# A change to a kernel

A Trainium2 kernel in raw Bass. Each change is traced through the code before it is run; then its result is given, and at the end why.

## The inputs

From the reference program:

~~~python
D_MODEL = 2048
BATCH = 1
SEQ = 512
DEPTH = 2
DEC_BATCH = 8
DEC_SEQ = 16
PAST_LEN = 128
CHUNK = 64
PLE_DIM = 256
POOL_W = 1024
POOL_WINDOWS = (2, 4, 8, 16)
POOL_GROUPS = len(POOL_WINDOWS)
POOL_GW = POOL_W // POOL_GROUPS
POOL_HIST = max(POOL_WINDOWS) - 1
RET_HEADS = 4
RET_DK = 256
RET_DV = 256
RET_W = RET_HEADS * RET_DV
MIX_W = POOL_W + RET_W
IN_W = 2 * POOL_W + 2 * RET_HEADS * RET_DK + 2 * RET_W
ROPE_BASE = 10000.0
EPS = 1e-6
GN_EPS = 1e-5
kernel_name = 'hymba_pool_retnet_streaming_step'
_drawn_inputs = setup_inputs
def setup_inputs(seed: int = 0) -> dict:
    key = jax.random.key(seed)
    ks = jax.random.split(key, 20)
    f32 = jnp.float32
    nrm = lambda k, s, sc: jax.random.normal(k, s, f32) * sc
    return {
        'x_prompt': nrm(ks[0], (BATCH, SEQ, D_MODEL), 1.0),
        'x_sample': nrm(ks[1], (DEC_BATCH, DEC_SEQ, D_MODEL), 1.0),
        'p_prompt': nrm(ks[2], (DEPTH, BATCH, SEQ, PLE_DIM), 1.0),
        'p_sample': nrm(ks[3], (DEPTH, DEC_BATCH, DEC_SEQ, PLE_DIM), 1.0),
        'state_pool': nrm(ks[4], (DEPTH, DEC_BATCH, POOL_HIST, POOL_W), 1.0),
        'state_ret': nrm(ks[5], (DEPTH, DEC_BATCH, RET_HEADS, RET_DK, RET_DV), 0.1),
        'g_mix': 1.0 + nrm(ks[6], (DEPTH, D_MODEL), 0.02),
        'w_in': nrm(ks[7], (DEPTH, D_MODEL, IN_W), D_MODEL ** -0.5),
        'w_pool': nrm(ks[8], (DEPTH, POOL_GROUPS, POOL_GW, POOL_GW), POOL_GW ** -0.5),
        'pool_scale': 1.0 + nrm(ks[9], (DEPTH, POOL_W), 0.02),
        'g_gn': 1.0 + nrm(ks[10], (DEPTH, RET_W), 0.02),
        'w_out': nrm(ks[11], (DEPTH, MIX_W, D_MODEL), MIX_W ** -0.5),
        'g_ple': 1.0 + nrm(ks[12], (DEPTH, D_MODEL), 0.02),
        'w_pg': nrm(ks[13], (DEPTH, D_MODEL, D_MODEL), D_MODEL ** -0.5),
        'w_ple': nrm(ks[14], (DEPTH, PLE_DIM, D_MODEL), PLE_DIM ** -0.5),
        'g_final': 1.0 + nrm(ks[15], (D_MODEL,), 0.02),
    }
def setup_inputs(seed=0):
    import zlib
    import numpy as np
    out = dict(_drawn_inputs(seed))
    spreads = {}
    factors = {'pool_scale': 6.807, 'g_gn': 6.091, 'g_ple': 8.0, 'g_final': 2.746}
    for name, (base, spread) in spreads.items():
        noise = np.random.default_rng([zlib.crc32(name.encode()), seed]).standard_normal(out[name].shape)
        drawn = base * np.exp(spread * noise) if base else spread * noise
        out[name] = __import__('jax').numpy.asarray(drawn.astype(out[name].dtype))
    for name, factor in factors.items():
        out[name] = (out[name] * factor).astype(out[name].dtype)
    return out
~~~

## The kernel

This version passes the check below. Parts that the changes do not touch are left out, as marked.

~~~python
from contextlib import ExitStack
import concourse.bass as bass
from concourse import mybir
F32 = mybir.dt.float32
F32R = mybir.dt.float32r
ALU = mybir.AluOpType
ACT = mybir.ActivationFunctionType
P = 128
D = 2048
DEPTH = 2
NPT = 4
NP = NPT * P
NT = NPT + 1
TOK = NT * P
SB, SL = 8, 16
HEADS = 4
DH = 256
# ... lines 18 to 21 left out
NW = 512
KT = D // P
# ... lines 24 to 26 left out
G_OUT = D // NW
KINDS = ("uq", "kv", "gt") * HEADS + ("out",) * G_OUT + ("pg",) * G_OUT
G_LAYER = len(KINDS)
# ... lines 30 to 46 left out
def side_units():
# ... lines 48 to 65 left out
    u += [("sum", 2 * DEPTH), ("row", 2 * DEPTH)]
    assert len(set(u)) == len(u)
    return {key: i for i, key in enumerate(u)}
EMPTIED = emptied()
UNIT = side_units()
def ready(*key):
    return UNIT[key] + 1
def freed(*key):
    return UNIT[key] + 3
def count(q, t):
    return EMPTIED[q, t][1]
# ... lines 77 to 81 left out
C_VP = C_D2 + NT
# ... lines 83 to 85 left out
PC = (0, KT, 2 * KT)
PC_LAYER = 3 * KT
PC_FIN = DEPTH * PC_LAYER
STREAMS = (0, 4, 2, 6, 1, 5, 3, 7)
BLOCK = 2 * SL
STACK = 3 * SL
STACK_BASE = 64
# ... lines 93 to 99 stand in the diff
    with ExitStack() as ctx:
        def sb(name, shape, dt=F32):
            return ctx.enter_context(nc.sbuf_tensor(name, shape, dt))
        def shared(first, second):
            with nc.sbuf_tensor(*first) as one_tensor:
                pass
# ... lines 106 to 108 left out
        def sem(name):
            return ctx.enter_context(nc.semaphore(name))
        HT = sb("HT", [P, KT, NP])
        HS = sb("HS", [P, D])
        Ahi = sb("Ahi", [P, KT, TOK], F32R)
        Alo = sb("Alo", [P, KT, TOK], F32R)
        raw = sb("raw", [P, 2, 2, NW])
# ... lines 116 to 122 left out
        vd = sb("vd", [P, 2, DH])
        XF, X = shared(("XF", [P, 4, NW], F32), ("X", [P, 4, NW], F32R))
        qTm = sb("qTm", [P, 2, SB * BLOCK])
# ... lines 126 to 129 left out
        rstd_row = sb("rstd_row", [P, NP])
        stage, XK = shared(("stage", [P, 2, NW], F32), ("XK", [P, SB // 2, DH], F32R))
        ident = sb("ident", [P, P])
        ones = sb("ones", [P, P])
        par = sb("par", [P, PC_FIN + KT])
        primer = sb("primer", [P, 1])
        ssq = sb("ssq", [P, G_OUT])
# ... lines 137 to 139 left out
        rstd = sb("rstd", [P, NT])
# ... lines 141 to 149 left out
        pooledT, wpool, hist = kT, Sp, vd[:, 1]
        wide = (XF[:, 0:2], XF[:, 2:4])
        pT = XF[:].rearrange("p a n -> p (a n)")[:, 0:2 * TOK].rearrange("p (c n) -> p c n", c=2)
        wple_hi, wple_lo = X[:, 0:2], X[:, 2:4]
        pool_hi, pool_lo, wpool_hi, wpool_lo = X[:, 0:2], X[:, 2:4], XK[:, 0:2], XK[:, 2:4]
        kv_hi, kv_lo = stage[:, 0].bitcast(F32R), stage[:, 1].bitcast(F32R)
        wple = Ss[:, 0:2].rearrange("p a b c -> p (a b c)").rearrange("p (k n) -> p k n", k=2)
# ... lines 157 to 164 stand in the diff
            return HT[:, HEADS * 2 + 2 * h:HEADS * 2 + 2 * h + 2].rearrange("p a n -> p (a n)") \
                .rearrange("p (t c) -> p t c", t=NPT)
# ... lines 167 to 174 stand in the diff
                k = K_PG[2 * p - 4]
                return Ahi[:, k:k + 2, 0:NP], Alo[:, k:k + 2, 0:NP]
            return Whi[:, p % 2], Wlo[:, p % 2]
        def pairs_in(q, s):
            if q == DEPTH * G_LAYER - 1 and s >= 10:
                return {10: (PAIRS - 2,), 11: (PAIRS - 1,)}.get(s, ())
            return (s // 2 + 1,) if s % 2 == 0 else ()
        kv_parts = nc.dram_tensor("kv_parts", [P, 3, NW], F32, kind="Internal").ap()
        zeros = nc.dram_tensor("zeros", [STACK_BASE, SB // 2, DH], F32, kind="Internal").ap()
        hresT = nc.dram_tensor("h_residual_t", [P, KT, NP], F32, kind="Internal").ap()
        hresS = nc.dram_tensor("h_residual_s", [P, D], F32, kind="Internal").ap()
        tables, settled, zeroed = sem("tables"), sem("settled"), sem("zeroed")
        par_in, ident_in, hs_in, rope_in, cs_in = (sem(n) for n in ("par_in", "ident_in", "hs_in", "rope_in", "cs_in"))
        x_in = [sem(f"x_in{c}") for c in range(len(X_GROUPS))]
        w_landed = [sem("w_landed0"), sem("w_landed1")]
        w_hi, w_lo, w_used = sem("w_hi"), sem("w_lo"), sem("w_used")
        xs_first = sem("xs_first")
        w_first, first_w, first_hi, first_lo = (sem(n) for n in ("w_first", "first_w", "first_hi", "first_lo"))
        acc_ready = sem("acc_ready")
        acc_out = {"A": sem("acc_out_a"), "V": sem("acc_out_v")}
        side_ready, side_free = sem("side_ready"), sem("side_free")
        a_hi, a_lo, t_high = sem("a_hi"), sem("a_lo"), sem("t_high")
        sq_done, sq_added, ssq_done = sem("sq_done"), sem("sq_added"), sem("ssq_done")
        ms_done, rstd_done, diag_done = sem("ms_done"), sem("rstd_done"), sem("diag_done")
        cs_scaled, rot_done, q_rot, pooled = sem("cs_scaled"), sem("rot_done"), sem("q_rot"), sem("pooled")
        head_in, upool_out, x_zeroed = sem("head_in"), sem("upool_out"), sem("x_zeroed")
        zeros_out, x_cleared = sem("zeros_out"), sem("x_cleared")
        s_in = [sem(f"s_in{j}") for j in range(4)]
        s_out = [sem(f"s_out{j}") for j in range(4)]
        sp_out = sem("sp_out")
        qtm_in, vd_in = sem("qtm_in"), sem("vd_in")
        kv_split, kv_written, kv_stacked = sem("kv_split"), sem("kv_written"), sem("kv_stacked")
        wpool_high, wpool_low, pool_high, pool_low = (sem(n) for n in ("wpool_high", "wpool_low", "pool_high", "pool_low"))
        os_ready, os_free = sem("os_ready"), sem("os_free")
        gn_in, gn_pow = sem("gn_in"), sem("gn_pow")
        o_norm, silu_done, mix_done, hs_mix = sem("o_norm"), sem("silu_done"), sem("mix_done"), sem("hs_mix")
        hres_out, res_in = sem("hres_out"), sem("res_in")
        p_in, p_high, p_low = sem("p_in"), sem("p_high"), sem("p_low")
        wple_in, wple_high, wple_low = sem("wple_in"), sem("wple_high"), sem("wple_low")
        sig_done, gated, h_new = sem("sig_done"), sem("gated"), sem("h_new")
        ch_pool, ch_rot, ch_gn, ch_gate, ch_ms = (sem(n) for n in ("ch_pool", "ch_rot", "ch_gn", "ch_gate", "ch_ms"))
        gfin_in, gmul_done = sem("gfin_in"), sem("gmul_done")
# ... lines 217 to 224 stand in the diff
        w_ple_v = a["w_ple"].rearrange("l (k p) c -> l p k c", p=P)
        w_pool_v = a["w_pool"].rearrange("l g (k p) c -> l g p k c", p=P)
        st_v = a["state_ret"].rearrange("l b h (k p) c -> l b h p k c", p=P)
        nst_v = a["new_ret_sample"].rearrange("l b h (k p) c -> l b h p k c", p=P)
        nsp_v = a["new_ret_prompt"].rearrange("l b h (k p) c -> l b h p k c", p=P)
        hist_v = a["state_pool"].rearrange("l b j c -> l (b j) c")
# ... lines 231 to 234 left out
        def load_x(e, c):
            k = slice(*X_GROUPS[c])
            e.dma_start(HT[:, k], a["x_t"][:, k, 0:NP]).then_inc(x_in[c], 16)
            e.dma_start(xs[:, k], a["x_t"][:, k, NP:TOK]).then_inc(x_in[c] if c else xs_first, 16)
        def x_group(k):
            return next(c for c, (first, end) in enumerate(X_GROUPS) if first <= k < end)
        @block.sync
        def _(sp):
            def load_pair(m):
                q, p = divmod(m, PAIRS)
                l, n = divmod(q, G_LAYER)
                k = order_of(q)[2 * p]
                for kk in range(2):
                    dst = raw[:, p % 2, kk, :]
# ... lines 249 to 254 left out
                    sp.dma_start(dst, src).then_inc(w_first if m == 0 and kk == 0 else w_landed[p % 2], 16)
                    if m == 0 and kk == 0:
                        sp.dma_start(par[:], a["c_par"]).then_inc(par_in, 16)
                    if m == 0 and kk == 1:
                        load_x(sp, 1)
                        sp.wait_ge(x_in[0], 16)
            load_pair(0)
            for m in range(1, DEPTH * G_LAYER * PAIRS):
# ... lines 263 to 289 stand in the diff
            po.memset(mhalf[:], -0.5).then_inc(zeroed, 1)
            po.memset(qTm[:], 0.0).then_inc(zeroed, 1)
            po.wait_ge(x_in[0], 16)
            load_x(po, 2)
            load_x(po, 3)
# ... lines 295 to 298 left out
            po.dma_start(HS[:], xs_v).then_inc(hs_in, 16)
            po.dma_start(ident[:], a["c_ident"]).then_inc(ident_in, 16)
# ... lines 301 to 303 left out
            def rsqrt(n):
                po.wait_ge(ms_done, n)
                settle(po)
                nc.gpsimd.tensor_tensor(rstd[:], ms[:], mhalf[:], ALU.pow).then_inc(rstd_done, 1)
            for l in range(DEPTH):
                if l:
                    for c in range(G_OUT):
                        po.wait_ge(h_new, H_NEW * (l - 1) + (2 * c + 1 if c < G_OUT - 1 else H_NEW))
                        settle(po)
                        k = slice(4 * c, 4 * c + 4)
                        po.dma_start(hresT[:, k], HT[:, k]).then_inc(hres_out, 16)
                    po.dma_start(hresS, HS[:]).then_inc(hres_out, 16)
# ... lines 316 to 324 left out
                for h in range(HEADS):
# ... lines 326 to 333 left out
                    po.dma_start(hist[0:SB * HIST, :], hist_v[l, :, h * DH:(h + 1) * DH]).then_inc(head_in, 16)
# ... lines 335 to 347 left out
                    po.wait_ge(acc_out["V"], count(q, 1))
                    settle(po)
                    po.dma_start(a["new_pool_prompt_t"][l, h], Z[:, 0:2, NP - HIST:NP]).then_inc(upool_out, 16)
                    po.wait_ge(acc_out["A"], count(q, NPT))
                    settle(po)
                    for b in range(SB):
                        po.dma_start(a["new_pool_sample"][l, b, :, h * DH:(h + 1) * DH],
                                     Z[b * SL + 1:(b + 1) * SL, NPT, 0:DH]).then_inc(upool_out, 16)
# ... lines 356 to 378 left out
                for g in range(G_OUT):
                    if g:
                        po.wait_ge(acc_out["V"], count(l * G_LAYER + Q_OUT + g - 1, NPT))
# ... lines 382 to 384 left out
                    k = slice(4 * g, 4 * g + 4)
# ... lines 386 to 396 left out
            for dst, cols in ((gfin_lo, slice(0, D // 2)), (gfin_hi, slice(D // 2, D))):
                po.dma_start(dst, a["g_final"][cols].partition_broadcast(P)).then_inc(gfin_in, 16)
            po.wait_ge(gfin_in, 32)
            po.wait_ge(ssq_done, 2 * DEPTH * G_OUT + 3)
            settle(po)
            nc.gpsimd.tensor_tensor(HS[:, 0:D // 2], HS[:, 0:D // 2], gfin_lo, ALU.mult).then_inc(gmul_done, 1)
            nc.gpsimd.tensor_tensor(HS[:, D // 2:D - NW], HS[:, D // 2:D - NW], gfin_hi[:, 0:D // 2 - NW], ALU.mult) \
                .then_inc(gmul_done, 1)
            for i, cols in enumerate((slice(0, NPT), slice(NPT, NT))):
                if i == 0:
                    po.wait_ge(side_free, freed("sum", 2 * DEPTH))
                else:
# ... lines 409 to 414 stand in the diff
            po.wait_ge(sp_out, DEPTH * HEADS * 16)
        @block.scalar
        def _(ac):
            def load_table(n, func):
                ac.wait_ge(tables, n)
# ... lines 420 to 422 left out
            def hi(m):
# ... lines 424 to 431 left out
                nc.scalar.activation(w_parts(m)[0], raw[:, p % 2], ACT.Copy).then_inc(w_hi, 1)
            def conv_hi(c, i):
                l, part = divmod(c, 3)
                k = ORDERS[part][i]
                scale = par[:, l * PC_LAYER + PC[part] + k:][:, 0:1]
                if c == 0:
                    ac.wait_ge(x_in[x_group(k)], 32)
                    nc.scalar.activation(Ahi[:, k, NP:TOK], xs[:, k], ACT.Copy, scale=scale)
                else:
                    last_q = l * G_LAYER + (0, Q_OUT, Q_PG)[part] - 1
                    ac.wait_ge(w_used, last_q * PAIRS + order_of(last_q).index(k) // 2 + 3)
                    if part == 0:
                        ac.wait_ge(h_new, H_NEW * (l - 1) + (k // 4 * 2 + 1 if k < 12 else 6 + k - 11))
# ... lines 445 to 448 left out
                    else:
                        ac.wait_ge(acc_out["V"], count(l * G_LAYER + Q_OUT + k // 4, k % 4))
                nc.scalar.activation(Ahi[:, k, 0:NP], HT[:, k], ACT.Copy, scale=scale).then_inc(a_hi, 1)
            def t_hi(l, part, j):
                ac.wait_ge(side_ready, ready("s", l, part, j))
                bank = side[:, UNIT["s", l, part, j] % 2]
                for i, k in enumerate(ORDERS[part][4 * j:4 * j + 4]):
                    col = l * PC_LAYER + PC[part] + k
                    last = nc.scalar.activation(Ahi[:, k, NP:TOK], bank[:, i * P:(i + 1) * P], ACT.Copy,
                                                scale=par[:, col:col + 1])
# ... lines 459 to 464 left out
            def square(nn, k):
# ... lines 466 to 468 left out
                nc.scalar.activation(stage[:, k % 2], HT[:, k], ACT.Square).then_inc(sq_done, 1)
            def square_sample(nn, g):
                ac.wait_ge(sq_added, nn * KT + (4 * g + 3 if nn else KT - 1))
                nc.scalar.activation(stage[:, 0], HS[:, g * NW:(g + 1) * NW], ACT.Square, accum_out=ssq[:, g:g + 1]) \
                    .then_inc(ssq_done, 1)
            def squares(nn, g, s, first):
                if s == first and g:
                    ac.wait_ge(ssq_done, nn * G_OUT + g)
# ... lines 477 to 485 left out
            def empty(q, t, out, func=ACT.Copy, scale=1.0):
                wait_acc(q, t)
                nc.scalar.activation(out, acc[:, t], func, scale=scale).then_inc(acc_out["A"], 1)
            ac.wait_ge(par_in, 16)
            ac.wait_ge(x_in[0], 16)
            nc.scalar.activation(Ahi[:, 0, 0:NP], HT[:, 0], ACT.Copy, scale=par[:, PC[0]:PC[0] + 1]).then_inc(a_hi, 1)
# ... lines 492 to 495 left out
            nc.scalar.activation(Whi[:, 0, 1], raw[:, 0, 1], ACT.Copy).then_inc(w_hi, 1)
            conv_hi(0, 1)
            for l in range(DEPTH):
                def heads_uq(h):
# ... lines 500 to 502 left out
                    elif l:
                        ac.wait_ge(h_new, H_NEW * l)
# ... lines 505 to 509 left out
                def kv_and_gates(h, extra=lambda s: None):
# ... lines 511 to 517 left out
                    def kv_jobs(s):
                        if s == 1:
# ... lines 520 to 522 left out
                            nc.scalar.activation(wpool_hi, wpool[:], ACT.Copy).then_inc(wpool_high, 1)
                        if s == 4:
                            ac.wait_ge(pooled, hh + 1)
                            nc.scalar.activation(pool_hi, pooledT[:, :, 0:NP], ACT.Copy).then_inc(pool_high, 1)
# ... lines 527 to 537 left out
                    ac.wait_ge(side_ready, ready("qs", l, h))
# ... lines 539 to 541 left out
                    def decayed_chunk(c):
                        if c >= 2:
                            ac.wait_ge(side_ready, ready("d", l, h, c - 2))
                        nc.scalar.activation(vd[:, c % 2], Z[:, c, DH:NW], ACT.Copy,
                                             scale=head[:, C_VP:C_VP + 1]).then_inc(vd_in, 1)
                    def split_kv():
# ... lines 548 to 551 left out
                        nc.scalar.activation(kv_hi[:, DH:NW], Z[:, NPT, DH:NW], ACT.Copy).then_inc(kv_split, 1)
# ... lines 553 to 573 left out
                    def gate_jobs(s):
                        if s == 0:
                            ac.wait_ge(head_in, hh * 48 + 48)
                            ac.wait_ge(acc_out["A"], count(q, NPT))
# ... lines 578 to 583 left out
                    for t in range(NPT):
                        ac.wait_ge(acc_out["V"], count(q + 1, t))
                        nc.scalar.activation(Z[:, t], Z[:, t], ACT.Silu).then_inc(silu_done, 1)
                    ac.wait_ge(side_ready, ready("ds", l, h, SB - 1))
                    empty(q + 1, NPT, stage[:, 0], ACT.Silu, rstd[:, NPT:NT])
                def first_jobs(s):
                    if l == 0:
# ... lines 591 to 608 left out
                        if s == 12:
                            ac.wait_ge(hs_in, 16)
                            for g in range(G_OUT):
                                if g:
                                    ac.wait_ge(ssq_done, g)
                                square_sample(0, g)
                    else:
# ... lines 616 to 619 left out
                        if s == 4:
                            ac.wait_ge(gated, l * G_OUT * NT)
# ... lines 622 to 625 left out
                ac.wait_ge(rstd_done, 2 * l + 1)
# ... lines 627 to 639 left out
                def out_jobs(s):
# ... lines 641 to 644 left out
                    if s == 12:
                        ac.wait_ge(p_in, 16 * (l + 1))
                        ac.wait_ge(os_ready, HEADS * (l + 1))
                        nc.scalar.activation(pT_hi[:], pT, ACT.Copy).then_inc(p_high, 1)
                def later_out_jobs(s, g):
                    if s == 3:
                        ac.wait_ge(acc_out["V"], count(l * G_LAYER + Q_OUT + g - 1, NPT))
# ... lines 652 to 663 left out
                def split_wple(g):
                    ac.wait_ge(wple_in, (l * G_OUT + g + 1) * 16)
                    if g:
                        ac.wait_ge(side_ready, ready("ple", l, g - 1, NT - 1))
                    else:
                        ac.wait_ge(p_low, l + 1)
                    nc.scalar.activation(wple_hi, wple, ACT.Copy).then_inc(wple_high, 1)
                def pg_jobs(s):
                    if s < 4:
                        conv_hi(3 * l + 2, 12 + s)
                    for j in {0: (1,), 2: (2,), 5: (3,)}.get(s, ()):
                        t_hi(l, 2, j)
                    if s == 3:
                        ac.wait_ge(acc_out["V"], count(l * G_LAYER + Q_PG - 1, NPT))
# ... lines 678 to 680 left out
                    if s == 15:
                        load_table(2 * l + 2, ACT.Sigmoid)
                def later_pg_jobs(s, g):
                    if s == 0:
                        split_wple(g)
                    if s == 4:
# ... lines 687 to 694 stand in the diff
                    if g == G_OUT - 1 and l + 1 < DEPTH:
                        if 2 <= s < 14:
                            conv_hi(3 * l + 3, s - 2)
                        if s == 13:
                            t_hi(l + 1, 0, 0)
                def gates(g):
                    q, n = l * G_LAYER + Q_PG + g, (l * G_OUT + g) * NT
                    for t in range(NPT):
                        if q == DEPTH * G_LAYER - 1 and t == NPT - 1:
                            left, right = slice(0, NP // 2), slice(NP // 2, NP)
                            ac.wait_ge(half_scaled, 1)
                            nc.scalar.activation(stage[:, 1, left], stage[:, 1, left], ACT.Sigmoid).then_inc(half_sig, 1)
                            ac.wait_ge(acc_out["V"], count(q, t))
                            nc.scalar.activation(stage[:, 1, right], stage[:, 1, right], ACT.Sigmoid).then_inc(sig_done, 1)
                            ac.wait_ge(half_new, 1)
                            nc.scalar.activation(last_sq[t][:, left], HT[:, 12 + t, left], ACT.Square).then_inc(half_sq, 1)
                            ac.wait_ge(h_new, H_NEW * (DEPTH - 1) + 6 + t + 1)
                            nc.scalar.activation(last_sq[t][:, right], HT[:, 12 + t, right], ACT.Square).then_inc(sq_done, 1)
                            return
                        ac.wait_ge(acc_out["V"], count(q, t))
                        nc.scalar.activation(stage[:, t % 2], stage[:, t % 2], ACT.Sigmoid).then_inc(sig_done, 1)
                        if q == DEPTH * G_LAYER - 1:
                            ac.wait_ge(h_new, H_NEW * (DEPTH - 1) + 6 + t + 1)
                            nc.scalar.activation(last_sq[t], HT[:, 12 + t], ACT.Square).then_inc(sq_done, 1)
                    ac.wait_ge(gated, n + 3)
                    empty(q, NPT, stage[:, 0], ACT.Sigmoid, rstd[:, NPT:NT])
                stream(l * G_LAYER + Q_PG, pg_jobs)
                ac.wait_ge(rstd_done, 2 * l + 2)
                gates(0)
# ... lines 724 to 742 stand in the diff
            ac.wait_ge(ys_first, 1)
            ac.dma_start(a["y_sample"].rearrange("b s n -> (b s) n")[:, 0:HALF_S], HS[:, 0:HALF_S]).then_inc(y_out, 16)
        @block.vector
        def _(ve):
            ve.sem_inc(w_lo, 2)
# ... lines 748 to 758 left out
            def lo(m):
# ... lines 760 to 764 left out
                nc.vector.tensor_tensor(wlo, raw[:, p % 2], whi.bitcast(F32), ALU.subtract).then_inc(w_lo, 1)
            def residue(out, whole, k, col, lead):
                return nc.vector.scalar_tensor_tensor(out=out, in0=whole, scalar=par[:, col + k:col + k + 1],
                                                      in1=lead.bitcast(F32), op0=ALU.mult, op1=ALU.subtract)
            def conv_lo(c, i):
# ... lines 770 to 774 left out
                residue(Alo[:, k, 0:NP], HT[:, k], k, col, Ahi[:, k, 0:NP]).then_inc(a_lo, 1)
# ... lines 776 to 787 left out
            def evac(key, write):
                ve.wait_ge(side_ready, ready(*key))
                write(side[:, UNIT[key] % 2]).then_inc(side_free, 1)
# ... lines 791 to 794 left out
            def add_square(nn, k):
                j = nn * KT + k
                ve.wait_ge(sq_done, j + 1)
                if k == 0:
                    nc.vector.tensor_copy(sqacc, stage[:, 0]).then_inc(sq_added, 1)
                else:
                    ve.wait_ge(sq_added, j)
                    nc.vector.tensor_tensor(sqacc, sqacc, stage[:, k % 2], ALU.add).then_inc(sq_added, 1)
            def mean_square(nn):
                evac(("sum", nn), copy(msum[:, 0:NPT]))
                ve.wait_ge(ssq_done, nn * G_OUT + G_OUT)
# ... lines 806 to 810 left out
                nc.vector.tensor_scalar(ms[:], msum[:], 1.0 / D, EPS, ALU.mult, ALU.add).then_inc(ms_done, 1)
            def diagonals(nn):
                ve.wait_ge(rstd_done, nn + 1)
# ... lines 814 to 818 left out
            def rstd_rows(nn):
                evac(("row", nn), copy(rstd_row[:]))
                ve.wait_ge(side_free, freed("row", nn))
            def rotate(n, t, off, q):
                if n:
                    ve.wait_ge(rot_done, n)
                ve.wait_ge(acc_out["A"], count(q, t))
# ... lines 826 to 833 left out
            def scaled(q, t, out):
                ve.wait_ge(acc_ready, q * NPT + t + 1)
                nc.vector.tensor_tensor(out, acc[:, t], rstd_row[:], ALU.mult).then_inc(acc_out["V"], 1)
            ve.wait_ge(w_first, 16)
            nc.vector.tensor_copy(Whi[:, 0, 0], raw[:, 0, 0]).then_inc(first_w, 1)
# ... lines 839 to 842 left out
            residue(Alo[:, 0, 0:NP], HT[:, 0], 0, PC[0], Ahi[:, 0, 0:NP]).then_inc(first_lo, 1)
# ... lines 844 to 849 left out
            for l in range(DEPTH):
                def first_jobs(s):
# ... lines 852 to 872 left out
                    if s == 14:
                        rstd_rows(2 * l)
                        ve.wait_ge(cs_in, 16 * (l + 1))
                        nc.vector.tensor_tensor(cs[:], cs[:], rstd_row[:].unsqueeze(1).to_broadcast([P, 2, NP]),
                                                ALU.mult).then_inc(cs_scaled, 1)
# ... lines 878 to 1071 left out
                def add_residual(g):
                    q = l * G_LAYER + Q_OUT + g
                    ve.wait_ge(res_in, (l * G_OUT + g + 1) * 32)
                    for t in range(NT):
# ... lines 1076 to 1080 left out
                        nc.vector.tensor_tensor(out, acc[:, t], Z[:, t], ALU.add).then_inc(acc_out["V"], 1)
# ... lines 1082 to 1112 left out
                def add_tile(t):
                    ve.wait_ge(gated, ((l + 1) * G_OUT - 1) * NT + t + 1)
                    out = HT[:, 12 + t] if t < NPT else HS[:, D - NW:D]
                    nc.vector.tensor_tensor(out, out, Z[:, t], ALU.add).then_inc(h_new, 1)
                def gated_bank(g, t):
                    if t < NPT:
                        ve.wait_ge(sig_done, (l * G_OUT + g) * NPT + t + 1)
                    else:
                        ve.wait_ge(acc_out["A"], count(l * G_LAYER + Q_PG + g, NPT))
                    nc.vector.tensor_tensor(Z[:, t], stage[:, t % 2], Z[:, t], ALU.mult).then_inc(gated, 1)
                def gate_ple(g):
# ... lines 1124 to 1127 left out
                    if g:
                        ve.wait_ge(ssq_done, (2 * l + 2) * G_OUT + g)
                    else:
                        ve.wait_ge(ssq_done, (2 * l + 2) * G_OUT)
                    if q == DEPTH * G_LAYER - 1:
                        for t in range(NPT - 1):
                            if t >= 2:
                                ve.wait_ge(gated, n * NT + t - 1)
# ... lines 1136 to 1144 left out
                        ve.wait_ge(gated, n * NT + t - 1)
# ... lines 1146 to 1150 left out
                        nc.vector.tensor_tensor(Z[:, t, left], stage[:, 1, left], Z[:, t, left], ALU.mult).then_inc(half_gated, 1)
                        ve.wait_ge(sig_done, n * NPT + t + 1)
                        nc.vector.tensor_tensor(Z[:, t, right], stage[:, 1, right], Z[:, t, right], ALU.mult).then_inc(gated, 1)
# ... lines 1154 to 1156 left out
                        ve.wait_ge(gated, n * NT + t + 1)
                        nc.vector.tensor_tensor(HT[:, 12 + t, right], HT[:, 12 + t, right], Z[:, t, right], ALU.add).then_inc(h_new, 1)
# ... lines 1159 to 1161 left out
                    for t in range(2):
                        gated_tile(t)
                        ve.wait_ge(gated, n * NT + t + 1)
# ... lines 1165 to 1167 left out
                def add_ple(g):
                    ve.wait_ge(gated, (l * G_OUT + g + 1) * NT)
                    tiles, cols = HT[:, 4 * g:4 * g + 4], HS[:, g * NW:(g + 1) * NW]
                    nc.vector.tensor_tensor(tiles, tiles, Z[:, 0:NPT], ALU.add).then_inc(h_new, 1)
                    nc.vector.tensor_tensor(cols, cols, Z[:, NPT], ALU.add).then_inc(h_new, 1)
# ... lines 1173 to 1189 left out
                def later_pg_jobs(s, g):
# ... lines 1191 to 1194 left out
                    if s == 3:
                        ve.wait_ge(h_new, H_NEW * l + 2 * g)
# ... lines 1197 to 1207 left out
                for g in range(1, G_OUT):
                    stream(l * G_LAYER + Q_PG + g, lambda s: later_pg_jobs(s, g))
                    gate_ple(g)
                if l + 1 < DEPTH:
                    for t in range(NT):
                        add_tile(t)
# ... lines 1214 to 1228 stand in the diff
            mean(nc.vector.tensor_tensor(ssq2[:, 1:2], ssq2[:, 0:1], ssq[:, 2:3], ALU.add))
            mean.wait()
# ... lines 1231 to 1242 stand in the diff
            nc.vector.scalar_tensor_tensor(out=HS[:, D - NW:D], in0=HS[:, D - NW:D], scalar=rstd[:, NPT:NT],
                                           in1=gfin_hi[:, D // 2 - NW:D // 2], op0=ALU.mult, op1=ALU.mult) \
# ... lines 1245 to 1250 stand in the diff
            pe.wait_ge(zeroed, 1)
            for _ in range(16):
                nc.tensor.matmul(side[:, 0, 0:P], ones[:], ones[:], start=True, stop=True)
            def mm(out, lhsT, rhs, start=True, stop=True):
                return nc.tensor.matmul(out, lhsT, rhs, start=start, stop=stop)
            def stream(q, jobs=lambda s: None, first_of=None, tail=lambda s: None):
                ks, flipped = order_of(q), KINDS[q % G_LAYER] != "kv"
                def tile(s, t):
                    k = ks[s]
                    p, kk = divmod(s, 2)
                    if s == 0 and q:
                        e, n = EMPTIED[q - 1, t]
                        pe.wait_ge(acc_out[e], n)
                    if q == 0 and s == 0:
                        pe.wait_ge(a_lo, 1)
                    elif first_of and t == 0:
# ... lines 1267 to 1271 left out
                    first, last = s == 0, s == KT - 1
                    if flipped and t < NPT:
                        cols = slice(t * P, (t + 1) * P)
                        mm(acc[:, t], hi[:, cols], Ahi[:, k, 0:NP], first, False)
                        mm(acc[:, t], lo[:, cols], Ahi[:, k, 0:NP], False, False)
                        done = mm(acc[:, t], hi[:, cols], Alo[:, k, 0:NP], False, last)
# ... lines 1278 to 1333 left out
            def unit(*key):
                pe.wait_ge(side_free, UNIT[key] + 1)
                return side[:, UNIT[key] % 2]
            def turn_sample(l, part, j):
# ... lines 1338 to 1340 left out
                last.then_inc(side_ready, 1)
            def sums(nn):
# ... lines 1343 to 1348 left out
                last.then_inc(side_ready, 1)
            def last_sums(i):
                nn = 2 * DEPTH
                if i == 0:
                    pe.wait_ge(sq_added, nn * KT + KT - 2)
                elif i == 1:
                    pe.wait_ge(sq_done, nn * KT + KT - 1)
                else:
                    pe.wait_ge(half_sq, 1)
                bank = unit("sum", nn)
                part = (sqacc, *last_sq[2:])[i]
                for t in range(NPT):
                    if i == 2 and t == 2:
                        pe.wait_ge(sq_done, nn * KT + KT)
                    last = nc.tensor.matmul(bank[:, t:t + 1], part[:, t * P:(t + 1) * P], ones[:, 0:1],
                                            start=(i == 0 and t == 0), stop=(i == 2), skip_group_check=True)
                if i == 2:
                    last.then_inc(side_ready, 1)
            def rows(nn):
                bank = unit("row", nn)
                pe.wait_ge(diag_done, nn + 1)
                mm(bank, ones[:], diag.rearrange("p t n -> p (t n)")).then_inc(side_ready, 1)
            for l in range(DEPTH):
                def first_jobs(s):
                    if l:
                        for j in {0: (1,), 2: (2,), 5: (3,)}.get(s, ()):
                            if j == 3:
                                pe.wait_ge(h_new, H_NEW * l)
# ... lines 1377 to 1392 left out
                def kv_and_gates(h, extra=lambda s: None):
                    hh, q = l * HEADS + h, l * G_LAYER + 3 * h + 1
                    def band():
                        bank = unit("band", l, h)
                        r = SB * HIST
                        for ch in range(2):
                            out, cols = bank[:, ch * P:(ch + 1) * P], slice(ch * P, (ch + 1) * P)
# ... lines 1400 to 1402 left out
                    def pool_map(i):
                        bank = unit("map", l, h, i)
                        for c in range(2):
                            if i < 2:
                                cols = slice(i * P, (i + 1) * P)
# ... lines 1408 to 1443 left out
                    def scores(i, tiles):
# ... lines 1445 to 1449 left out
                        last.then_inc(side_ready, 1)
                    def output(c):
# ... lines 1452 to 1458 left out
                        last.then_inc(side_ready, 1)
                    def update(c):
# ... lines 1461 to 1465 left out
                        last.then_inc(side_ready, 1)
# ... lines 1467 to 1478 left out
                    def stream_update(n):
# ... lines 1480 to 1485 left out
                        mm(bank, XK[0:STACK_ROWS, s, half * P:(half + 1) * P], X[0:STACK_ROWS, s]) \
                            .then_inc(side_ready, 1)
# ... lines 1488 to 1549 left out
                def ple(g, i):
                    bank = unit("ple", l, g, i)
                    for c in range(2):
                        first, last = c == 0, c == 1
                        if i < NPT:
                            cols = slice(i * P, (i + 1) * P)
                            mm(bank, wple_hi[:, c, cols], pT_hi[:, c, 0:NP], first, False)
                            mm(bank, wple_lo[:, c, cols], pT_hi[:, c, 0:NP], False, False)
                            done = mm(bank, wple_hi[:, c, cols], pT_lo[:, c, 0:NP], False, last)
                        else:
                            mm(bank, pT_hi[:, c, NP:TOK], wple_hi[:, c], first, False)
                            mm(bank, pT_hi[:, c, NP:TOK], wple_lo[:, c], False, False)
                            done = mm(bank, pT_lo[:, c, NP:TOK], wple_hi[:, c], False, last)
                    done.then_inc(side_ready, 1)
                def pg_jobs(s):
                    for j in {0: (1,), 2: (2,), 5: (3,)}.get(s, ()):
                        if j == 3:
                            pe.wait_ge(acc_out["V"], count(l * G_LAYER + Q_PG - 1, NPT))
# ... lines 1568 to 1578 left out
                def later_pg_jobs(s, g):
                    if s == 3:
                        pe.wait_ge(wple_low, l * G_OUT + g + 1)
                    if s % 2 and 3 <= s <= 11:
                        ple(g, s // 2 - 1)
                    if g == G_OUT - 1 and l + 1 < DEPTH and s == 13:
# ... lines 1585 to 1623 stand in the diff
    import numpy as np
    n = np.arange(P)
    pos = np.concatenate([np.arange(NP), PAST + np.arange(P) % SL]).astype(np.float32)
    half = DH // 2
    inv = np.float32(1.0) / (np.float32(10000.0) ** (np.arange(half, dtype=np.float32) / np.float32(half)))
    ang = (pos[:, None] * inv[None, :].astype(np.float32)).astype(np.float32).astype(np.float64)
    rope = np.concatenate([np.cos(ang), np.sin(ang)], axis=1).reshape(NT, P, DH).transpose(1, 0, 2)
    cs = np.stack([np.cos(ang[0:NP]).T, np.sin(ang[0:NP]).T], axis=1)
    head = np.zeros((HEADS, P, C_HEAD))
    b, i = n // SL, n % SL
    same = b[:, None] == b[None, :]
    key_scale = DH ** -0.5
    for h in range(HEADS):
# ... lines 1637 to 1644 left out
        t[:, C_GP], t[:, C_GS] = g ** P, g ** SL
        t[:, C_KS] = g ** (SL - 1.0 - i) * key_scale
# ... lines 1647 to 1656 left out
def _layouts(inputs):
    import numpy as np
    def columns(prompt, sample):
        rows = np.concatenate([np.asarray(prompt)[..., 0, :, :],
                               np.asarray(sample).reshape(*sample.shape[:-3], SB * SL, sample.shape[-1])], axis=-2)
        parts = rows.reshape(*rows.shape[:-1], rows.shape[-1] // P, P)
        return np.moveaxis(parts, (-1, -2), (0, -2))
    def scales(*names):
        return np.concatenate([np.asarray(inputs[n]) for n in names], axis=-1).reshape(-1, KT, P)
    x_t = columns(inputs["x_prompt"], inputs["x_sample"])
    p_t = columns(inputs["p_prompt"], inputs["p_sample"])
    layers = np.stack([scales("g_mix"), scales("pool_scale", "g_gn"), scales("g_ple")], axis=1)
    par = np.concatenate([layers.reshape(DEPTH * 3 * KT, P), np.asarray(inputs["g_final"]).reshape(KT, P)], axis=0).T
    return {"x_t": x_t, "p_t": p_t, "c_par": par}
def kernel(**inputs):
    import numpy as _np
# ... lines 1673 to 1677 left out
    for name, value in [(n, inputs[n]) for n in _INS] + list(_layouts(inputs).items()) + list(_tables().items()):
        value = _np.ascontiguousarray(value)
        arrays[f"in_{name}"] = value
        a[name] = nc.dram_tensor(f"in_{name}", value.shape, _mybir.dt.from_np(value.dtype), kind="ExternalInput").ap()
    for name, shape in _OUTS:
        a[name] = nc.dram_tensor(f"out_{name}", shape, F32, kind="ExternalOutput").ap()
# ... lines 1684 to 1690 stand in the diff
~~~

## The check

Each version is built for the chip and then run in the instruction-level simulator with its race detector on. The run must end, and the outputs must be finite and agree with the reference within bounds. A version can fail by a data race, a semaphore race, a deadlock, NaN or inf, wrong values, a read of memory that it has not written, or a refusal by the build. The simulator fills memory that was never written with NaN and refuses most reads of bytes that still belong to an earlier tile.

## Change 1, to the kernel above

~~~diff
--- before.py
+++ after.py
@@ -93,7 +93,7 @@
 STACK_ROWS = STACK_BASE + STACK
 X_GROUPS = ((0, 1), (1, 2), (2, 3), (3, 4), (4, 8), (8, 12), (12, 16))
 H_NEW = 2 * (G_OUT - 1) + NT
-KTOK = 8
+Y_POOL = 3
 HALF_S = (D - NW) // 2
 UPOOL = 16 * (SB + 1)
 def build(nc, a):
@@ -157,8 +157,6 @@
         sqacc = Ss[:, 2].rearrange("p b c -> p (b c)")
         xs = Z[:, 0:NPT].rearrange("p t n -> p (t n)").rearrange("p (k n) -> p k n", k=KT)
         last_sq = (qT[:, 0, 0:NP], qT[:, 1, 0:NP], kT[:, 0, 0:NP], kT[:, 1, 0:NP])
-        y_tok = [m[:].rearrange(s).rearrange("p (t n) -> p t n", t=2)
-                 for m, s in ((raw, "p a b n -> p (a b n)"), (XF, "p a n -> p (a n)"))]
         gfin_lo = cs[:].rearrange("p a n -> p (a n)")
         gfin_hi = rope[:].rearrange("p t n -> p (t n)")[:, 0:D // 2]
         def o_tokens(h):
@@ -167,8 +165,6 @@
         acc = psum("acc", [P, NT, NW])
         side = psum("side", [P, 2, NW])
         osb = psum("osb", [P, NW])
-        def turned_bank(i):
-            return (osb[:], *(acc[:, t] for t in range(NPT)))[i % NT]
         def w_parts(m):
             p = m % PAIRS
             if m // PAIRS == DEPTH * G_LAYER - 1 and 2 <= p < PAIRS - 2:
@@ -217,8 +213,8 @@
         y_done, ys_first, ys_last, y_out = sem("y_done"), sem("ys_first"), sem("ys_last"), sem("y_out")
         half_scaled, half_sig, half_gated, half_new, half_sq = (sem(n) for n in (
             "half_scaled", "half_sig", "half_gated", "half_new", "half_sq"))
-        yv_done, ys_mid = sem("yv_done"), sem("ys_mid")
-        g_done, yt_ready, yt_done = sem("g_done"), sem("yt_ready"), sem("yt_done")
+        ys_mid, g_done, row_twice, row_copied, yp_done = (sem(n) for n in (
+            "ys_mid", "g_done", "row_twice", "row_copied", "yp_done"))
         w_in_v = a["w_in"].rearrange("l (k p) (s c) -> l p k s c", p=P, s=6)
         w_out_v = a["w_out"].rearrange("l (k p) c -> l p k c", p=P)
         w_pg_v = a["w_pg"].rearrange("l (k p) c -> l p k c", p=P)
@@ -263,27 +259,21 @@
                 sp.wait_ge(w_lo, m + 1)
                 load_pair(m)
             ys = a["y_sample"].rearrange("b s n -> (b s) n")
-            for i in range(2):
-                sp.wait_ge(yt_done, i + 1)
-                sp.dma_start(a["y_prompt"][0:P, i * NW:(i + 1) * NW], y_tok[0][:, 0, i * NW:(i + 1) * NW]) \
-                    .then_inc(y_out, 16)
-            for i in range(2):
-                sp.wait_ge(y_done, i + 1)
-                sp.dma_start(a["y_prompt_t"][:, i], HT[:, KTOK + i]).then_inc(y_out, 16)
-            for i in range(1, NPT):
-                k = KTOK + 2 * i
-                sp.wait_ge(y_done, 2 * i + 2)
-                sp.dma_start(a["y_prompt_t"][:, k - KTOK:k - KTOK + 2], HT[:, k:k + 2]).then_inc(y_out, 16)
-            for i, written, n in ((2, yt_done, 3), (3, yt_done, 4), (4, yv_done, 1), (5, yt_done, 5),
-                                  (7, yv_done, 2), (6, yt_done, 6)):
-                t, cols = i // 2, slice(i % 2 * NW, (i % 2 + 1) * NW)
-                sp.wait_ge(written, n)
-                sp.dma_start(a["y_prompt"][t * P:(t + 1) * P, cols], y_tok[t // 2][:, t % 2, cols]).then_inc(y_out, 16)
-            sp.wait_ge(ys_last, 1)
-            sp.dma_start(ys[:, D - NW:D], HS[:, D - NW:D]).then_inc(y_out, 16)
-            sp.wait_ge(ys_mid, 1)
-            sp.dma_start(ys[:, HALF_S:D - NW], HS[:, HALF_S:D - NW]).then_inc(y_out, 16)
-            sp.wait_ge(y_out, 16 * 4 * NPT)
+            stores = 0
+            for first, end, written in ((3, 4, y_done), (4, 5, y_done), (5, 7, y_done), (0, 1, yp_done), (7, 9, y_done),
+                                        (1, 2, yp_done), (9, 11, y_done), (2, 3, yp_done), (11, 13, y_done),
+                                        (D, D, ys_last), (D, D, ys_mid), (13, 15, y_done), (15, 16, y_done)):
+                if written is ys_last:
+                    sp.wait_ge(ys_last, 1)
+                    sp.dma_start(ys[:, D - NW:D], HS[:, D - NW:D]).then_inc(y_out, 16)
+                elif written is ys_mid:
+                    sp.wait_ge(ys_mid, 1)
+                    sp.dma_start(ys[:, HALF_S:D - NW], HS[:, HALF_S:D - NW]).then_inc(y_out, 16)
+                else:
+                    sp.wait_ge(written, end if written is yp_done else end - Y_POOL)
+                    sp.dma_start(a["y_prompt_t"][:, first:end], HT[:, first:end]).then_inc(y_out, 16)
+                stores += 1
+            sp.wait_ge(y_out, 16 * (stores + 1))
         @block.gpsimd
         def _(po):
             po.memset(ones[:], 1.0).then_inc(zeroed, 1)
@@ -409,6 +399,11 @@
                     po.wait_ge(ms_done, 2 * DEPTH + 1)
                 settle(po)
                 nc.gpsimd.tensor_tensor(rstd[:, cols], ms[:, cols], mhalf[:, cols], ALU.pow).then_inc(rstd_done, 1)
+                if i == 0:
+                    po.wait_ge(g_done, Y_POOL)
+                    po.wait_ge(row_copied, 1)
+                    for k in range(Y_POOL):
+                        nc.gpsimd.tensor_tensor(HT[:, k], HT[:, k], rstd_row[:], ALU.mult).then_inc(yp_done, 1)
             po.wait_ge(upool_out, DEPTH * HEADS * UPOOL)
             for j in range(4):
                 po.wait_ge(s_out[j], DEPTH * HEADS * 32)
@@ -687,8 +682,8 @@
                         ac.wait_ge(h_new, H_NEW * l + 2 * g)
                         ac.wait_ge(gated, (l * G_OUT + g) * NT)
                     squares(2 * l + 2, g - 1, s, 4)
-                    if g == G_OUT - 1 and l + 1 == DEPTH and s >= 9:
-                        for k in {9: (0,), 10: (1,), 11: (2,), 12: (3,), 13: (4,), 14: (5,), 15: (6, 7)}[s]:
+                    if g == G_OUT - 1 and l + 1 == DEPTH:
+                        for k in {9: (0,), 10: (1,), 11: (2,)}.get(s, ()):
                             ac.wait_ge(sq_done, 2 * DEPTH * KT + 12)
                             nc.scalar.activation(HT[:, k], HT[:, k], ACT.Copy,
                                                  scale=par[:, PC_FIN + k:PC_FIN + k + 1]).then_inc(g_done, 1)
@@ -724,19 +719,13 @@
                 for g in range(1, G_OUT):
                     stream(l * G_LAYER + Q_PG + g, lambda s: later_pg_jobs(s, g))
                     gates(g)
-            ac.wait_ge(rstd_done, 2 * DEPTH + 1)
-            for i in (0, 1, 2, 3, 5, 6):
-                t, part = divmod(i, 2)
-                ac.wait_ge(yt_ready, i + 1)
-                nc.scalar.activation(y_tok[t // 2][:, t % 2, part * NW:(part + 1) * NW], turned_bank(i), ACT.Copy,
-                                     scale=rstd[:, t:t + 1]).then_inc(yt_done, 1)
-                if i == 1:
-                    ac.wait_ge(gated, DEPTH * G_OUT * NT - 2)
-                    empty(DEPTH * G_LAYER - 1, NPT, stage[:, 0], ACT.Sigmoid, rstd[:, NPT:NT])
-                if i == 3:
-                    ac.wait_ge(h_new, H_NEW * DEPTH)
-                    nc.scalar.activation(vd[:].rearrange("p a b -> p (a b)"), HS[:, D - NW:D], ACT.Square,
-                                         accum_out=ssq[:, 3:4]).then_inc(ssq_done, 1)
+            ac.wait_ge(row_twice, 1)
+            nc.scalar.activation(rstd_row[:], acc[:, 0], ACT.Copy).then_inc(row_copied, 1)
+            ac.wait_ge(gated, DEPTH * G_OUT * NT - 2)
+            empty(DEPTH * G_LAYER - 1, NPT, stage[:, 0], ACT.Sigmoid, rstd[:, NPT:NT])
+            ac.wait_ge(h_new, H_NEW * DEPTH)
+            nc.scalar.activation(vd[:].rearrange("p a b -> p (a b)"), HS[:, D - NW:D], ACT.Square,
+                                 accum_out=ssq[:, 3:4]).then_inc(ssq_done, 1)
             ac.wait_ge(gmul_done, 2)
             ac.wait_ge(rstd_done, 2 * DEPTH + 2)
             nc.scalar.activation(HS[:, 0:HALF_S], HS[:, 0:HALF_S], ACT.Copy, scale=rstd[:, NPT:NT]).then_inc(ys_first, 1)
@@ -1214,15 +1203,13 @@
             evac(("sum", 2 * DEPTH), lambda bank: nc.vector.tensor_scalar(
                 ms[:, 0:NPT], bank[:, 0:NPT], 1.0 / D, EPS, ALU.mult, ALU.add))
             ve.wait_ge(side_ready, ready("row", 2 * DEPTH))
-            for k in range(KTOK, KT):
-                nc.vector.scalar_tensor_tensor(out=HT[:, k], in0=HT[:, k], scalar=par[:, PC_FIN + k:PC_FIN + k + 1],
-                                               in1=side[:, UNIT["row", 2 * DEPTH] % 2], op0=ALU.mult, op1=ALU.mult) \
-                    .then_inc(y_done, 1)
-            def write_turned(i):
-                t, part = divmod(i, 2)
-                ve.wait_ge(yt_ready, i + 1)
-                nc.vector.tensor_scalar(y_tok[t // 2][:, t % 2, part * NW:(part + 1) * NW], turned_bank(i),
-                                        rstd[:, t:t + 1], None, ALU.mult).then_inc(yv_done, 1)
+            def scale_tiles(first, end):
+                for k in range(first, end):
+                    nc.vector.scalar_tensor_tensor(out=HT[:, k], in0=HT[:, k],
+                                                   scalar=par[:, PC_FIN + k:PC_FIN + k + 1],
+                                                   in1=side[:, UNIT["row", 2 * DEPTH] % 2], op0=ALU.mult,
+                                                   op1=ALU.mult).then_inc(y_done, 1)
+            scale_tiles(Y_POOL, 11)
             ve.wait_ge(ssq_done, 2 * DEPTH * G_OUT + 3)
             mean(nc.vector.tensor_tensor(ssq2[:, 0:1], ssq[:, 0:1], ssq[:, 1:2], ALU.add))
             mean.wait()
@@ -1231,12 +1218,12 @@
             mean(nc.vector.tensor_scalar(msum[:, NPT:NT], ssq2[:, 1:2], D * EPS, None, ALU.add))
             gated_bank(G_OUT - 1, NPT)
             add_tile(NPT)
-            write_turned(4)
+            scale_tiles(11, 12)
             mean.wait()
             ve.wait_ge(ssq_done, 2 * DEPTH * G_OUT + G_OUT)
             nc.vector.tensor_scalar(ms[:, NPT:NT], ssq[:, 3:4], msum[:, NPT:NT], 1.0 / D, ALU.add, ALU.mult) \
                 .then_inc(ms_done, 1)
-            write_turned(7)
+            scale_tiles(12, 13)
             ve.wait_ge(gfin_in, 32)
             ve.wait_ge(gmul_done, 2)
             ve.wait_ge(rstd_done, 2 * DEPTH + 2)
@@ -1245,6 +1232,7 @@
                 .then_inc(ys_last, 1)
             nc.vector.tensor_scalar(HS[:, HALF_S:D - NW], HS[:, HALF_S:D - NW], rstd[:, NPT:NT], None, ALU.mult) \
                 .then_inc(ys_mid, 1)
+            scale_tiles(13, KT)
         @block.tensor
         def _(pe):
             pe.sem_inc(w_used, 2)
@@ -1585,39 +1573,22 @@
                         turn_sample(l + 1, 0, 0)
                 for g in range(1, G_OUT if l + 1 < DEPTH else G_OUT - 1):
                     stream(l * G_LAYER + Q_PG + g, lambda s: later_pg_jobs(s, g))
-            def turn_back(i):
-                t, part = divmod(i, 2)
-                bank = turned_bank(i)
-                if i == 0:
-                    pe.wait_ge(g_done, KTOK)
-                elif i < NT:
-                    e, n = EMPTIED[DEPTH * G_LAYER - 1, i - 1]
-                    pe.wait_ge(acc_out[e], n)
-                else:
-                    pe.wait_ge(yt_done, i - NT + 1)
-                for k in range(4):
-                    last = nc.tensor.transpose(bank[:, k * P:(k + 1) * P], HT[:, 4 * part + k, t * P:(t + 1) * P],
-                                               ident[:])
-                last.then_inc(yt_ready, 1)
             def last_rows():
                 bank = unit("row", 2 * DEPTH)
                 pe.wait_ge(rstd_done, 2 * DEPTH + 1)
-                for t in range(NPT):
-                    last = mm(bank[:, t * P:(t + 1) * P], rstd[:, t:t + 1].to_broadcast([P, P]), ident[:])
-                last.then_inc(side_ready, 1)
+                pe.wait_ge(acc_out["V"], count(DEPTH * G_LAYER - 1, 0))
+                for out, written in ((bank, side_ready), (acc[:, 0], row_twice)):
+                    for t in range(NPT):
+                        last = mm(out[:, t * P:(t + 1) * P], rstd[:, t:t + 1].to_broadcast([P, P]), ident[:])
+                    last.then_inc(written, 1)
             def tail_jobs(s):
-                if s == 4:
-                    for i in range(3):
-                        last_sums(i)
-                    turn_back(0)
-                    turn_back(1)
-                if s == 5:
+                for i in {4: (0, 1), 5: (2,)}.get(s, ()):
+                    last_sums(i)
+                if s == 7:
                     last_rows()
             stream(DEPTH * G_LAYER - 1, lambda s: later_pg_jobs(s, G_OUT - 1), tail=tail_jobs)
-            for i in range(2, 2 * NPT):
-                turn_back(i)
 _INS = ["x_sample", "state_pool", "state_ret", "w_in", "w_pool", "w_out", "w_pg", "w_ple", "g_final"]
-_OUTS = [("y_prompt", (NP, KTOK * P)), ("y_prompt_t", (P, KT - KTOK, NP)), ("y_sample", (SB, SL, D)),
+_OUTS = [("y_prompt_t", (P, KT, NP)), ("y_sample", (SB, SL, D)),
          ("new_pool_prompt_t", (DEPTH, HEADS, P, 2, HIST)), ("new_ret_prompt", (DEPTH, 1, HEADS, DH, DH)),
          ("new_pool_sample", (DEPTH, SB, HIST, HEADS * DH)), ("new_ret_sample", (DEPTH, SB, HEADS, DH, DH))]
 def _tables():
@@ -1684,7 +1655,6 @@
     build(nc, a)
     r = _run(nc, [arrays], core_ids=[0])
     out = {name: r.results[0][f"out_{name}"] for name, _ in _OUTS}
-    turned = out.pop("y_prompt_t").transpose(2, 1, 0).reshape(NP, D - KTOK * P)
-    out["y_prompt"] = _np.concatenate([out["y_prompt"], turned], axis=1).reshape(1, NP, D)
+    out["y_prompt_t"] = out["y_prompt_t"].transpose(2, 1, 0).reshape(1, NP, D)
     out["new_pool_prompt_t"] = out["new_pool_prompt_t"].transpose(0, 4, 1, 3, 2).reshape(DEPTH, 1, HIST, HEADS * DH)
     return tuple(out[name] for name, _ in _OUTS if name in out)
~~~

### Trace

1. The hunks, in the order of the diff.
 - `KTOK = 8` becomes `Y_POOL = 3`.
 - `y_tok` (views of `raw` and `XF`) and `turned_bank` (`osb` and `acc`) go.
 - Semaphores `yv_done`, `yt_ready`, `yt_done` go; `row_twice`, `row_copied`, `yp_done` come. The count is unchanged.
 - The SP stores become 13, from HT and HS, into `y_prompt_t`.
 - Pool gains three multiplies of `HT[:, 0..2]` by `rstd_row`.
 - ACT's g_final scaling shrinks from k=0..7 to k=0..2.
 - ACT's tail drops the turned tiles and copies `acc[:, 0]` into `rstd_row`.
 - DVE's final scaling runs k=3..15 through `scale_tiles`, in four calls.
 - PE drops `turn_back`. `last_rows` writes two banks and moves to tail step 7; `last_sums(2)` moves to step 5.
 - `_OUTS` and the host reshape change.

2. SP stores. k=3..15 are scaled by DVE in order, so k carries `y_done` = k-2. The entries wait for `end - Y_POOL`: (3,4) for 1, (4,5) for 2, (5,7) for 4, (7,9) for 6, (9,11) for 8, (11,13) for 10, (13,15) for 12, (15,16) for 13. Each equals the count after its last tile. The pool entries wait for `yp_done` 1, 2, 3. The ranges 0-1, 1-2, 2-3, 3-4, 4-5, 5-7, 7-9, 9-11, 11-13, 13-15, 15-16 cover all 16 tiles once. `stores` ends at 13 and ACT stores one slice, so `16 * (stores + 1)` = 224 is the full `y_out` total. The wait is for the total only, so the order in which DMAs finish cannot meet it early.

3. Who scales what? k=0..2: ACT multiplies by `par[:, PC_FIN + k]` and Pool by `rstd_row`. k=3..15: DVE does both in one `scalar_tensor_tensor`, with the row in the side bank. The calls are (3,11), (11,12), (12,13), (13,16): 8+1+1+3 = 13 tiles, no gap and no tile twice. ACT's dictionary `{9: (0,), 10: (1,), 11: (2,)}` gives `g_done` = 3, which is what Pool awaits.

4. Does DVE overwrite HT tiles that someone still reads? DVE first passes `side_ready` for "row". That comes from PE after `rstd_done` 2*DEPTH+1, from Pool after `side_free` for "sum", after PE's `last_sums(2)`, which waits `sq_done, nn * KT + KT`. All sixteen squares of HT have then finished, right half of tile 15 included. `turn_back`, the other late reader of HT, is removed. ACT's writes to k=0..2 wait `sq_done` 2*DEPTH*KT+12, which covers the squares of k 0..11, themselves behind `h_new`. No open reader is printed.

5. The new matmuls into `acc[:, 0]`. PE waits `acc_out["V"]` for `count(DEPTH * G_LAYER - 1, 0)`, so DVE's read of that bank in `scaled` has finished. The other group being built is the sample tile in `acc[:, 4]`, another bank. The Trainium skill's PSUM page says a starting matmul clears written bits over its bank and the quadrants written, so four starts in `acc[:, 0]` leave `acc[:, 4]` alone. Each of the four covers its own 128 columns and accumulates nothing later. With `rstd[:, t:t+1].to_broadcast([P, P])` stationary and `ident` moving, out[m, n] = rstd[n, t], so every partition gets the row. Both operands are fp32 SBUF, as in the old form. `last.then_inc(written, 1)` sits on the fourth matmul, and the skill's TensorE page has matmuls complete in program order, so `row_twice` covers all four.

6. The split of `last_sums`. i=0,1 now run at step 4 and i=2 at step 5, with sample matmuls between. Can these spoil the sums? They write `acc[:, 4]`, while the sums sit in a side bank; only `i == 0 and t == 0` starts there. `unit("sum", nn)` is called each time and waits for an already satisfied `side_free`. No other side unit is printed between sum and row. If the tail callback did not reach s=7 the row would never come; the lines of `stream` that call it are left out, but the sample tile has KT = 16 steps and 4 and 5 were already in use.

7. ACT overwrites `rstd_row`. Are DVE's reads by `scaled` finished? For the last group each tile goes from `scaled` to a sigmoid, `gated`, `h_new` and a square; `last_sums` waits for the squares, and `row_twice` comes after that through Pool and PE. Tile 3's halves run through `half_sq` and the last `sq_done`. `cs` scaling and row evacuations are earlier still. So the write after read is ordered by semaphores, with no reliance on queue order across engines. Later readers are Pool's three multiplies only, behind `row_copied`.

8. Pool's multiplies. `po.wait_ge(g_done, Y_POOL)` orders ACT's writes to HT; `row_copied` orders the row. Operands are SBUF fp32 [P, 512]; nothing is in PSUM, which the skill forbids to Pool. The three write distinct tiles and read none that another of the three wrote, so the warning that consecutive Pool instructions are no barrier between cores does not bite. Each core serves instructions in turn and completion needs all eight, so `yp_done` 1, 2, 3 means tiles 0, 1, 2. No `settle(po)` stands between these waits and the multiplies, unlike before the pow; its body is left out. The two waits are on the producers' own completion increments.

9. Is there a cycle? Pool issues the first pow before it waits for `row_copied`. PE needs that pow (`rstd_done` 2*DEPTH+1) for the rows, ACT needs the rows, Pool then proceeds. The second pow waits `ms_done` 2*DEPTH+1, from DVE after `ssq_done` +4, from ACT's last sample square, after `empty` of the sample bank, whose matmuls PE resumes after step 7. ACT's `row_twice` stands before that `empty`, but PE reaches `last_rows` without needing it. PE's wait for the pow needs Pool past `gmul_done` work, which needs `gfin_in` and `ssq_done` +3, from earlier ACT jobs. DVE runs `scale_tiles(3, 11)` on the side row and only then `gated_bank`, which needs the sample's `acc_out["A"]`. Every edge points forward.

10. The sample path. ACT waits `gated` 40-2 = 38, when tile 2's read of `stage[:, 0]` is done, then empties into it. `rstd[:, NPT:NT]` is still the old value, because Pool rewrites that column only in trip i=1, behind the square that follows. Pool's trip i=0 writes columns 0:NPT alone. ACT's removed `rstd_done` 2*DEPTH+1 wait guarded turned tiles that no longer exist; the final HS scaling keeps its wait for +2. `ys_last` and `ys_mid` increments are unchanged, so SP's middle stores are met before k=13..15 are scaled.

11. Host side. `y_prompt_t` is (P, KT, NP); `transpose(2, 1, 0).reshape(1, NP, D)` places feature k*128+p, matching HT. It stands first in `_OUTS`, so the returned tuple keeps y_prompt first. The `y_tok` views were aliases, so removing them frees no allocation and needs no space sum.

12. Weighing. No fault is found. The riskiest access is ACT's copy of `acc[:, 0]` over `rstd_row`; it closes by `ac.wait_ge(row_twice, 1)` together with PE's `acc_out["V"]` and `rstd_done` waits. What remains is the unseen `settle` and the unseen part of `stream`. The forecast is a pass.

Verdict before the run: it passes the check (chance of passing: 86 in 100).

### Result

The version passed the check. It also gave the right result on a Trainium2 chip.

## Why change 1 passed

A near version failed with a data race:

~~~text
PsumBankConflict: PSUM bank conflict (core 0): Activation READ(side) and the earlier DVE READ(side) both use PSUM bank 6, partitions 0-31, and nothing orders them: the earlier instruction is DVE instruction #1581 and engine Activation is only synchronized with DVE instructions through #1573.
[cut]
~~~

From that version to this one:

~~~diff
--- before.py
+++ after.py
@@ -214,5 +214,6 @@
         half_scaled, half_sig, half_gated, half_new, half_sq = (sem(n) for n in (
             "half_scaled", "half_sig", "half_gated", "half_new", "half_sq"))
-        ys_mid, g_done, row_copied, yp_done = (sem(n) for n in ("ys_mid", "g_done", "row_copied", "yp_done"))
+        ys_mid, g_done, row_twice, row_copied, yp_done = (sem(n) for n in (
+            "ys_mid", "g_done", "row_twice", "row_copied", "yp_done"))
         w_in_v = a["w_in"].rearrange("l (k p) (s c) -> l p k s c", p=P, s=6)
         w_out_v = a["w_out"].rearrange("l (k p) c -> l p k c", p=P)
@@ -719,6 +720,6 @@
                     stream(l * G_LAYER + Q_PG + g, lambda s: later_pg_jobs(s, g))
                     gates(g)
-            ac.wait_ge(side_ready, ready("row", 2 * DEPTH))
-            nc.scalar.activation(rstd_row[:], side[:, UNIT["row", 2 * DEPTH] % 2], ACT.Copy).then_inc(row_copied, 1)
+            ac.wait_ge(row_twice, 1)
+            nc.scalar.activation(rstd_row[:], acc[:, 0], ACT.Copy).then_inc(row_copied, 1)
             ac.wait_ge(gated, DEPTH * G_OUT * NT - 2)
             empty(DEPTH * G_LAYER - 1, NPT, stage[:, 0], ACT.Sigmoid, rstd[:, NPT:NT])
@@ -1576,7 +1577,9 @@
                 bank = unit("row", 2 * DEPTH)
                 pe.wait_ge(rstd_done, 2 * DEPTH + 1)
-                for t in range(NPT):
-                    last = mm(bank[:, t * P:(t + 1) * P], rstd[:, t:t + 1].to_broadcast([P, P]), ident[:])
-                last.then_inc(side_ready, 1)
+                pe.wait_ge(acc_out["V"], count(DEPTH * G_LAYER - 1, 0))
+                for out, written in ((bank, side_ready), (acc[:, 0], row_twice)):
+                    for t in range(NPT):
+                        last = mm(out[:, t * P:(t + 1) * P], rstd[:, t:t + 1].to_broadcast([P, P]), ident[:])
+                    last.then_inc(written, 1)
             def tail_jobs(s):
                 for i in {4: (0, 1), 5: (2,)}.get(s, ()):
~~~

The final row must reach DVE's `scale_tiles`, as `in1=side[:, UNIT["row", 2 * DEPTH] % 2]`, and `rstd_row`, which Pool multiplies by because Pool cannot access PSUM. ACT makes that copy.

In the near version ACT waited only for `ready("row", 2 * DEPTH)` and read the same side bank. That orders ACT behind PE, but not against DVE, which starts its eight multiplies of `scale_tiles(Y_POOL, 11)` on the same signal. The message names an unordered ACT read and DVE read of side, bank 6. The pair is likely this copy and one of those multiplies.

Both accesses are reads, yet they conflict: the Trainium skill's PSUM page counts reads against reads, and ScalarE with VectorE, on one bank and 32-partition quadrant.

Here PE writes the row twice, and ACT reads `acc[:, 0]` after `ac.wait_ge(row_twice, 1)` while DVE keeps the side bank. The new bank is safe: `pe.wait_ge(acc_out["V"], count(DEPTH * G_LAYER - 1, 0))` puts PE's write behind DVE's last emptying of it, the increment sits on the last matmul, and with `turn_back` gone no printed line touches `acc[:, 0]` afterwards. DVE's remaining row reads use another bank, so they need no order with ACT.

The trace in hindsight. The forecast was right. Steps 5 and 7 decided it: they close PE's reuse of `acc[:, 0]` and ACT's overwrite of `rstd_row`. One line of step 1 is false, without weight for the forecast: only eleven of the 13 SP stores go into `y_prompt_t`, and the two from HS go into `y_sample`. The main gap is one of omission: the trace never asked why the row is written twice, nor whether ACT and DVE could read one PSUM bank together, which is what the near version's run caught. Step 12 names the right access but treats it as an overwrite of `rstd_row`. Step 6 leaned on left-out lines of `stream`, and step 8 left the body of `settle` open. The pass settles that the tail jobs ran and that the missing `settle` before the multiplies raised no failure.

To carry over. When a change gives a second engine a read of a PSUM bank, check what orders it against the first engine's reads as well as its writes, since a ready signal from the producer orders neither reader against the other. A separate bank removes the need, provided its earlier reader is waited for.
